# A change to a kernel

A Trainium2 kernel in raw Bass. Each change is traced through the code before it is run; then its result is given, and at the end why.

## The inputs

From the reference program:

~~~python
D_MODEL = 1024
BATCH = 1
SEQ = 512
DEPTH = 1
ROPE_THETA = 500000.0
EPS = 1e-6
Q_BLOCK = 128
A_HEADS = 8
A_KV_HEADS = 2
A_HEAD_DIM = 64
A_ROT_DIM = A_HEAD_DIM // 4
IDX_HEADS = 8
IDX_DIM = 64
IDX_ROT_DIM = IDX_DIM // 4
INDEX_TOPK_MAX = 256
B_HEADS = 8
B_Q_RANK = 256
B_KV_RANK = 128
B_NOPE_DIM = 64
B_ROPE_DIM = 32
B_V_DIM = 64
D_FF = 2816
CONV_WIDTH = 3
A_Q_W = A_HEADS * A_HEAD_DIM
A_KV_W = A_KV_HEADS * A_HEAD_DIM
IDX_Q_W = IDX_HEADS * IDX_DIM
B_OUT_W = B_HEADS * B_V_DIM
IN_SPLITS = [A_Q_W, A_KV_W, A_KV_W, IDX_Q_W, IDX_DIM, IDX_HEADS,
             B_Q_RANK, B_KV_RANK, B_ROPE_DIM, D_MODEL, D_MODEL]
IN_PROJ_W = int(sum(IN_SPLITS))
IN_OFFSETS = [int(o) for o in np.cumsum(IN_SPLITS)[:-1]]
N_META = 16
GRID_W = 64
HEAD_DIM = 64
BLOCK = 128
A_HEADS_2 = 4
NA_ROWS_MAX = 8
NA_COLS = 16
C_HEADS = 8
C_KV_HEADS = 2
WINDOW = 128
T5_BUCKETS = 32
T5_MAX_DIST = 128
N_BRANCH = 3
BRANCH_W = 512
A_COLS = 3 * A_HEADS_2 * 2 * HEAD_DIM
NEG = -1e30
def setup_inputs(seed=0):
    out = dict(first_inputs(seed))
    for name, value in second_inputs(seed + 1).items():
        if name != "x":
            out[name + "_2"] = value
    return out
def setup_inputs(seed=0):
    import zlib
    import numpy as np
    out = dict(_drawn_inputs(seed))
    spreads = {}
    factors = {'norm_mix_g': 3.638,
     'idx_k_norm_g': 4.987,
     'q_a_norm_g': 8.0,
     'kv_a_norm_g': 8.0,
     'norm_ffn_g': 3.201,
     'conv_b': 5.322,
     'lambda_q2_2': 4.402,
     'lambda_k2_2': 8.0,
     'subln_gain_2': 2.935,
     'sink_logits_2': 8.0,
     'norm_ffn2_2': 3.074}
    for name, (base, spread) in spreads.items():
        noise = np.random.default_rng([zlib.crc32(name.encode()), seed]).standard_normal(out[name].shape)
        drawn = base * np.exp(spread * noise) if base else spread * noise
        out[name] = __import__('jax').numpy.asarray(drawn.astype(out[name].dtype))
    for name, factor in factors.items():
        out[name] = (out[name] * factor).astype(out[name].dtype)
    return out
~~~

## The kernel

This version passes the check below. Parts that the changes do not touch are left out, as marked.

~~~python
from contextlib import ExitStack
import math
import numpy as np
import concourse.bass as bass
from concourse import mybir
P = 128
D = 1024
SEQ = 512
META = 16
T = META + SEQ
KT = D // P
D_FF = 2816
F_TILES = D_FF // P
HALF = F_TILES // 2
TOPK = min(256, SEQ // 4)
EPS = 1e-6
# ... lines 17 to 19 left out
LINE = 2 * T - 1
# ... lines 21 to 32 left out
AX = mybir.AxisListType
VECTORS = [("norm_mix_g", 8), ("norm_ffn_g", 8), ("norm_final_g", 8), ("norm_ffn1_2", 8), ("norm_mix_2", 8),
           ("norm_ffn2_2", 8), ("final_norm_2", 8), ("q_a_norm_g", 2), ("kv_a_norm_g", 1), ("subln_gain_2", 1),
           ("idx_k_norm_g", 1)]
GAIN = {}
for _name, _n in VECTORS:
    GAIN[_name] = sum(n for _, n in VECTORS[:len(GAIN)])
N_VEC = sum(n for _, n in VECTORS)
IN1 = dict(a_q=0, a_k=512, a_v=640, i_q=768, i_k=1280, b_cq=1352, b_ckv=1608, b_kr=1736, g_a=1768, g_b=2792)
IN2 = dict(A2q=0, A2k=512, A2v=1024, B2q=1536, B2k=2048, B2v=2560, C2q=3072)
TILES = [(0, META)] + [(META + P * j, P) for j in range(SEQ // P)]
# ... lines 44 to 55 left out
    def turn(period, rot, rows, first=0):
        m = np.zeros((P, P), np.float32)
        f = np.zeros((P, 1), np.float32)
        inv = (np.float32(THETA) ** (-np.arange(0, rot, 2, dtype=np.float32) / np.float32(rot))).astype(np.float32)
        for base in range(first, rows, period):
            for d in range(rot // 2):
                m[base + rot // 2 + d, base + d] = -1.0
                m[base + d, base + rot // 2 + d] = 1.0
                f[base + d] = f[base + rot // 2 + d] = inv[d]
        return m, f
    turn_a, freq_a = turn(64, 16, P)
    turn_b, freq_b = turn(96, 32, 96, first=64)
    square = np.concatenate([np.eye(P, dtype=np.float32), turn_a, turn_b, freq_a, freq_b,
                             columns.astype(np.float32)], axis=1)
    return square, onehot, band
# ... lines 71 to 92 stand in the diff
    return phase[0] == "proj_out" or (phase[0] == "down" and phase[2] == 1)
def norm_events(count, split, summed=False):
    e = {"table_in": 1, "sq_ready": 0 if summed else count, "sq_used": 1 if summed else count, "root_ready": 1,
# ... lines 96 to 102 left out
def share_tiles(items, numbers, places, apart=()):
    tiles = [(n, k) for n in numbers for k in range(items[n][3])]
    at, out = 0, []
# ... lines 106 to 118 left out
def work_of_front():
    items, order, turned = [], [], []
# ... lines 121 to 123 left out
    def dense(n, first=0, end=None):
# ... lines 125 to 197 left out
BRANCHES = ("A2", "B2", "C2")
# ... lines 199 to 203 left out
def work_of_mixers():
    items, order = [], []
# ... lines 206 to 261 left out
    for turn, (name, i) in enumerate(TURNS):
# ... lines 263 to 270 left out
        before = BRANCHES[BRANCHES.index(name) - 1] if name != "A2" else None
# ... lines 272 to 323 left out
def events(phase):
    kind = phase[0]
    if kind == "norm":
        count, _, split = NORMS[phase[1]]
        return 1, norm_events(count, split, phase[1] in SUMMED)
# ... lines 329 to 338 left out
        e.update(s_full=48, scored=units, negm=units, probs=units, rinv=units, o_full=48, o_out=48,
                 o_hi=16, normal=32, pt_full=len(FRONT_TURNED), pt_a=len(FRONT_TURNED), o_low=4, turned=ropes, roped=ropes, rope_step=ropes,
                 cos_done=ropes, y_done=KT, added=KT, topped=4)
        return 1, e
    if kind == "mixers":
# ... lines 344 to 346 left out
        e.update(s_full=count["pair"], meta_scored=32, scored=UNITS, negm=UNITS, probs=UNITS, lam_step=16, mixed=32,
                 pt_full=len(TURNED), pt_a=len(TURNED), meta_full=len(META_TURNED),
                 meta_out=len(META_TURNED), o_low=4, o_full=48, rinv=16 + 64, o_out=48, o_hi=32, normal=64,
                 sink_exp=32, sink_sum=32, squares_in=4, o_root=4, o_rstd=4, o_scaled=4, gate_ready=gates,
                 y_done=branches, added=16, bias_ok=32)
        e.update({f"bias_in{r}": bias_landed(max(b for b in range(80) if b % RING == r)) for r in range(RING)})
        return 1, e
# ... lines 354 to 366 stand in the diff
        self.engine, self.turn = engine, 0
    def enter(self, index):
        self.before, self.turn = {}, 0
        for ph in PHASES[:index]:
# ... lines 371 to 376 stand in the diff
    def loop(self, first, last, body):
        with self.engine.Fori(first, last) as turn:
            self.turn = turn
            body(turn)
        self.turn = 0
    def straight(self, turn, body):
        self.turn = turn
        body(turn)
        self.turn = 0
def item_tiles(phase):
    return (HALF, HALF) if phase[0] == "down" else (KT, KT)
def more_tiles(index):
    for ph in PHASES[index + 1:]:
        if ph[0] in ("prologue", "index", "front", "mixers", "proj_out", "up", "down"):
# ... lines 391 to 397 stand in the diff
            return ctx.enter_context(nc.sbuf_tensor(name, shape, dt))
        def flat(ap):
            return ap.rearrange("p a b -> p (a b)")
        h = sb("h", [P, KT, T])
        xn_hi = sb("xn_hi", [P, KT, T], F32R)
        xn_lo = sb("xn_lo", [P, KT, T], F32R)
        hid_hi = sb("hid_hi", [P, HALF, T], F32R)
        hid_lo = sb("hid_lo", [P, HALF, T], F32R)
        merged = sb("merged", [P, KT, T])
# ... lines 407 to 409 left out
        qbuf = sb("qbuf", [P, 2, T])
        kbuf = sb("kbuf", [P, 2, T])
        vT = sb("vT", [P, T])
# ... lines 413 to 416 left out
        bias = sb("bias", [P, 2, 5, T])
        aux = sb("aux", [P, 7 * SEQ + 32])
        cos_a, sin_a = aux[:, 0:SEQ], aux[:, SEQ:2 * SEQ]
# ... lines 420 to 426 stand in the diff
        stats = sb("stats", [P, 44])
        eye, turn_a, turn_b = const[:, 0:P], const[:, P:2 * P], const[0:96, 2 * P:2 * P + 96]
# ... lines 429 to 447 left out
        tmp = [pt[:, b, :, :].rearrange("p a b -> p (a b)")[:, 0:T] for b in range(2)]
        square_sum = vT[:, :]
        root, rstd = vT[:, :], flat(v_tok[:, :, :])[:, 0:T]
        causal = [bias[:, 1, 1 + j, META:T] for j in range(4)]
        ping, rope_x = bias[:, 0, 0, META:T], bias[:, 1, 0, META:T]
        front_probs = [probs[:, 0, 0:SEQ], probs[:, 1, 0:SEQ], aux[:, 4 * SEQ:5 * SEQ], aux[:, 5 * SEQ:6 * SEQ]]
        front_rows = aux[:, 6 * SEQ:7 * SEQ].rearrange("p (t d) -> p t d", t=4)
# ... lines 455 to 460 stand in the diff
        isc = [bias[:, 0, 1 + j, META:T] for j in range(4)]
        flat_bias = bias[:, :, :, :].rearrange("p a b c -> p (a b c)")
# ... lines 463 to 474 left out
        mx, negm, rowsum, rinv = small[:, 0:2], small[:, 2:4], small[:, 4:6], small[:, 6:8]
        neg_lam, lam = small[:, 10:11], small[:, 12:16]
# ... lines 477 to 483 stand in the diff
        sco = ctx.enter_context(nc.psum_tensor("sco", [P, 4, 512], F32))
        turned_of = [acc[:, 2, :], sco[:, 3, :]]
# ... lines 486 to 493 left out
        S = {name: ctx.enter_context(nc.semaphore(name)) for name in EVENTS}
# ... lines 495 to 500 left out
        dve_setup, out_turned, out_copied, bias_zero, rotary_in = (
            ctx.enter_context(nc.semaphore(s)) for s in
# ... lines 503 to 520 left out
        def span(ap, blk):
            return ap[:, META:T] if blk == 1 else ap.rearrange("p (s n) -> p s n", s=2)
        def banks(ps, first, blk, rows=slice(0, P)):
            return ps[rows, first, 0:SEQ] if blk == 1 else ps[rows, first:first + 2, 0:T // 2]
        def one(ap):
            return ap.rearrange("p a t -> p (a t)")
        def one_col(table3, row, f):
            return table3[:, row, bass.ds(f, 1)]
        def norm_of(name, blk):
# ... lines 530 to 532 left out
                return (lambda k: merged[:, k, :]), cq_hi, cq_lo
            if name == "kv_a_norm_g":
                return (lambda k: merged[:, 2, :]), ckv_hi, ckv_lo
# ... lines 536 to 541 stand in the diff
                return qbuf[0:96, at % 2, META:T], turn_b, cos_b, sin_b, 96
            return (queries_a[at] if kind == "aq" else kbuf[:, at, META:T]), turn_a, cos_a, sin_a, P
        def front_values(u):
# ... lines 545 to 688 left out
                    def turn(i):
                        rows(0, 1, w_out[ph[1]], i * (2 * P), KT)
                        rows(1, 1, w_out[ph[1]], i * (2 * P) + P, KT)
                    n.loop(0, 4, turn)
                elif kind == "up":
                    def turn(i):
                        rows(0, 1, w_up[ph[1]], i * P + ph[2] * HALF * P, KT)
                        rows(1, 1, w_up[ph[1]], i * P + (ph[2] * HALF * P + D_FF), KT)
                        if ph == ("up", 1, 0):
                            copy_row(lines_dram.ap(), line_dram.ap()[1], i, LINE, P)
# ... lines 699 to 703 left out
                    def turn(i):
                        rows(0, 1, w, i * (2 * P), HALF)
                        rows(1, 1, w, i * (2 * P) + P, HALF)
                        if ph == ("down", 1, 0):
                            for head in range(2):
                                copy_row(near_dram.ap(), line_dram.ap()[0, 4:12], i * 2 + head, NEAR, P)
                        elif ph in (("down", 1, 1), ("down", 2, 0)):
                            copy_row(grids_dram.ap(), rpb_dram.ap().rearrange("h r c -> h (r c)"), i + 4 * (ph[1] - 1),
                                     GRID, GRID_W)
# ... lines 713 to 716 left out
            sp.wait_ge(out_done, 64)
        @block.gpsimd
        def _(pool):
# ... lines 720 to 725 stand in the diff
            for s in range(2):
                pool.memset(raw[s][:, :, :], 0.0).then_inc(fills, 1)
            for index, ph in enumerate(PHASES):
                n.enter(index)
                if sums_squares(ph):
# ... lines 731 to 736 stand in the diff
                                ins = pool.tensor_copy(square_sum[:, c0:T], probs[:, s, c0:T])
                            else:
                                ins = pool.tensor_tensor(square_sum[:, c0:T], square_sum[:, c0:T], probs[:, s, c0:T],
                                                         ALU.add)
                            ins.then_inc(S["sq_added"], 1)
                    n.straight(0, lambda i: add(i, True))
                    n.loop(1, 4, add)
                if ph == ("front",):
                    for what, j, *part in FRONT_ORDER:
                        if what == "rope":
                            x, _, cos, _, rows = rope_of(j)
                            pool.wait_ge(S[f"acc_free{j % 2}"], n.at(f"acc_free{j % 2}", k_of_item(j)))
                            pool.wait_ge(S["roped"], n.at("roped", ROPES[j]))
                            pool.tensor_tensor(rope_x[0:rows, :], x, cos[0:rows, :], ALU.mult).then_inc(S["cos_done"], 1)
# ... lines 751 to 754 left out
                        elif what == "turn" and j >= 31 and j % 2 and j + 2 < FRONT_VALUES:
                            for u in (j + 1, j + 2):
                                pool.wait_ge(S["rinv"], n.at("rinv", u + 1))
                                pool.tensor_scalar(front_probs[u % 4], front_probs[u % 4], rinv8[:, u % 8:u % 8 + 1], None,
                                                   ALU.mult).then_inc(S["normal"], 1)
                if ph == ("mixers",):
                    mask = columns.rearrange("p (a c) -> p a c", a=1).to_broadcast([P, NA_ROWS, GRID_W])
                    sums = 0
                    for what, j, *part in ORDER:
# ... lines 764 to 771 left out
                        elif what == "dense" and ITEMS[j][0] == "branch" and part[1] == 4 and ITEMS[j][1] != "A2":
                            sums += 1
                            pool.wait_ge(S["y_done"], n.at("y_done", KT + sums))
                            total = merged[:, ITEMS[j][2], META:T]
                            pool.tensor_tensor(total, total, gate_of[ITEMS[j][2]], ALU.add).then_inc(S["added"], 1)
# ... lines 777 to 783 stand in the diff
                    if x_ready:
# ... lines 785 to 791 stand in the diff
            def squares(count, blk, rows=P):
                for k in range(count):
                    pe.wait_ge(S["sq_ready"], n.at("sq_ready", k + 1))
                    for b, (c, size) in enumerate(segs(blk)):
# ... lines 796 to 801 stand in the diff
            def front():
                def dense(j, first, end):
                    kind, name, at, tiles = FRONT_ITEMS[j]
                    slot, k = j % 2, k_of_item(j)
                    if first == 0:
                        pe.wait_ge(S[f"split{slot}"], n.at(f"split{slot}", k))
                        pe.wait_ge(S[f"acc_free{slot}"], n.at(f"acc_free{slot}", k - 1))
# ... lines 809 to 813 left out
                    xh, xl = {"bq": (cq_hi, cq_lo), "bkv": (ckv_hi, ckv_lo)}.get(
# ... lines 815 to 821 left out
                    if end == tiles:
                        mm.then_inc(S[f"item_done{slot}"], 1)
# ... lines 824 to 1064 left out
            for index, ph in enumerate(PHASES):
                n.enter(index)
                kind = ph[0]
                if kind == "setup":
# ... lines 1069 to 1085 left out
                    for b in range(3):
                        size = min(352, LINE - 352 * b)
# ... lines 1088 to 1115 left out
                elif kind == "index":
                    def turn(i):
                        item(1, 1, KT, P, xn_hi, xn_lo, 1)
                        pe.wait_ge(S["acc_free1"], n.at("acc_free1", 1))
                        pe.wait_ge(S["roped"], n.at("roped", 0))
                        partners(turn_a, qbuf[:, 0, :], P, 0)
                        pe.wait_ge(S["roped"], n.at("roped", 1))
                        for u in range(8):
                            hh, j = divmod(u, 4)
                            if u >= 3:
                                pe.wait_ge(S["relu_ready"], n.at("relu_ready", u - 2))
                            r = slice(64 * hh, 64 * hh + 64)
                            pe.matmul(sco[:, 1 + u % 3, :], qbuf[r, 0, META + P * j:META + P * j + P],
                                      kbuf[r, 1, META:T], start=True, stop=True).then_inc(S["dots_full"], 1)
                    n.loop(0, 4, turn)
                elif kind == "front":
                    front()
                elif kind == "mixers":
# ... lines 1134 to 1143 stand in the diff
                    else:
                        n.straight(0, lambda i: turn(i, "hid_ready" if kind == "down" else "xn_ready"))
                        n.loop(1, turns, turn)
# ... lines 1147 to 1156 left out
        def _(act):
            n = Tally(act)
            def split_hi(slot, k, tiles):
                act.wait_ge(S[f"raw_in{slot}"], n.at(f"raw_in{slot}", 32 * k))
                act.wait_ge(S[f"item_done{slot}"], n.at(f"item_done{slot}", k - 1))
                act.activation(w_hi[slot][:, 0:tiles, :], raw[slot][:, 0:tiles, :], ACT.Copy).then_inc(
                    S[f"hi_ready{slot}"], 1)
            def table_for(func, k=1):
                act.wait_ge(S["table_in"], n.at("table_in", k - 1))
                act.activation(small[0:1, 71:72], small[0:1, 34:35], func).then_inc(S["table_in"], 1)
# ... lines 1167 to 1169 left out
            def norm(name, blk, split_first=False):
                count, rows, split = NORMS[name]
                src, hi, _ = norm_of(name, blk)
                c0 = META if blk == 1 else 0
# ... lines 1174 to 1183 left out
                act.activation(span(root, blk), banks(sco, 2, blk), ACT.Sqrt, scale=1.0 / (count * rows),
                               bias=eps).then_inc(S["root_ready"], 1)
# ... lines 1186 to 1191 left out
            def front(following):
                def take_item(j):
# ... lines 1194 to 1209 left out
                    elif kind == "gate":
# ... lines 1211 to 1214 left out
                        act.activation(gates_a[at] if name == "A1" else gates_b[at], acc[:, slot, :], ACT.Tanh,
                                       scale=0.5).then_inc(free, 1)
# ... lines 1217 to 1391 left out
            for index, ph in enumerate(PHASES):
                n.enter(index)
                kind = ph[0]
                own, following = item_tiles(ph), more_tiles(index)
# ... lines 1396 to 1409 left out
                elif kind == "prologue":
# ... lines 1411 to 1428 left out
                    act.wait_ge(S["acc_free0"], n.at("acc_free0", 3))
                    act.wait_ge(S["acc_free1"], n.at("acc_free1", 2))
                elif kind == "index":
                    def turn(i):
                        take(1, 1, qbuf[:, 0, META:T])
                        split_hi(1, 2, KT)
                        for u in range(8):
                            act.wait_ge(S["dots_full"], n.at("dots_full", u + 1))
                            if u >= 2:
                                act.wait_ge(S["isc_added"], n.at("isc_added", u - 1))
                            act.activation(probs[:, u % 2, 0:SEQ], sco[:, 1 + u % 3, :], ACT.Relu,
                                           scale=0.125).then_inc(S["relu_ready"], 1)
# ... lines 1441 to 1447 left out
                    mixers(following)
                elif kind == "resplit":
# ... lines 1450 to 1456 stand in the diff
                        for s in range(2):
                            if tiles[s]:
                                split_hi(s, 2, tiles[s])
                            if sums_squares(ph):
# ... lines 1461 to 1495 stand in the diff
                act.wait_ge(out_turned, g + 1)
                act.activation(x_tok[:, j, 512 * half:512 * half + 512], acc[:, g % 2, :], ACT.Copy).then_inc(
                    out_copied, 1)
        @block.vector
        def _(dve):
            n = Tally(dve)
            steps = [0]
            def step(ins):
                steps[0] += 1
                ins.then_inc(dve_setup, 1)
                dve.wait_ge(dve_setup, steps[0])
            top_steps = [0]
            def top(ins):
                top_steps[0] += 1
                ins.then_inc(top_step, 1)
# ... lines 1511 to 1521 left out
            def split_lo(slot, k, tiles):
                dve.wait_ge(S[f"hi_ready{slot}"], n.at(f"hi_ready{slot}", k))
                dve.tensor_tensor(w_lo[slot][:, 0:tiles, :], raw[slot][:, 0:tiles, :],
                                  w_hi[slot][:, 0:tiles, :].bitcast(F32), ALU.subtract).then_inc(S[f"split{slot}"], 1)
            def norm(name, blk):
# ... lines 1527 to 1529 left out
                c0 = META if blk == 1 else 0
# ... lines 1531 to 1549 left out
            def rotate(k, x, cos, sin, rows, bank, outs):
# ... lines 1551 to 1557 left out
                for dst in outs:
                    last = dve.tensor_tensor(dst, x[0:rows, META:T], partner[0:rows, :], ALU.add)
# ... lines 1560 to 1643 left out
            def mixers(following):
# ... lines 1645 to 1685 left out
                def mix_maps(pair):
# ... lines 1687 to 1696 left out
                    for to, size, at in ((0, SEQ, META), (SEQ, META, 0)):
                        last = dve.scalar_tensor_tensor(out=first[:, to:to + size], in0=second[:, at:at + size],
# ... lines 1699 to 1794 left out
            for index, ph in enumerate(PHASES):
                n.enter(index)
                kind = ph[0]
                own, following = item_tiles(ph), more_tiles(index)
                if kind == "setup":
                    dve.wait_ge(vec_turned, 3)
                    dve.wait_ge(fills, 4)
# ... lines 1802 to 1807 stand in the diff
                        size = min(352, LINE - 352 * b)
                        last = dve.tensor_scalar(lines_u[:, 352 * b:352 * b + size], sco[0:12, b, 0:size], 8.0, None,
                                                 ALU.mult)
# ... lines 1811 to 1813 left out
                    dve.tensor_scalar(rpb_pad[:, 48:79], rpb_rows, 8.0, None, ALU.mult).then_inc(tables, 1)
# ... lines 1815 to 1863 left out
                elif kind == "index":
                    def turn(i):
                        split_lo(1, 2, KT)
                        rotate(1, qbuf[:, 0, :], cos_a, sin_a, P, 0, [qbuf[:, 0, META:T]])
                        for u in range(8):
                            hh, j = divmod(u, 4)
                            dve.wait_ge(S["relu_ready"], n.at("relu_ready", u + 1))
                            dve.wait_ge(S["isc_added"], n.at("isc_added", max(u - 3, 0)))
                            w = index_w[:, j, bass.ds(i * 2 + hh, 1)]
                            dve.scalar_tensor_tensor(out=isc[j], in0=probs[:, u % 2, 0:SEQ], scalar=w,
                                                     in1=isc[j], op0=ALU.mult, op1=ALU.add).then_inc(
                                S["isc_added"], 1)
# ... lines 1876 to 1878 left out
                elif kind == "front":
                    dve.wait_ge(S["causal_in"], n.at("causal_in", 0))
                    for hh in range(2):
                        dve.tensor_copy(kbuf[64:96, hh, META:T], qbuf[64:96, 1, META:T]).then_inc(rotary_in, 1)
                    front(following)
                elif kind == "mixers":
                    mixers(following)
                elif kind == "resplit":
# ... lines 1887 to 1893 stand in the diff
                    factor = 0.5 if ph != ("down", 1, ph[2] if kind == "down" else 0) else 1.0
                    def turn(i, tiles=own):
                        for s in range(2):
                            dve.wait_ge(S[f"item_done{s}"], n.at(f"item_done{s}", 1))
                            x = span(one(h[:, bass.ds(i * 2 + s, 1), :]), blk)
                            dve.scalar_tensor_tensor(out=x, in0=banks(acc, 2 * s, blk), scalar=factor, in1=x,
# ... lines 1900 to 1941 stand in the diff
    "meta_tokens_2", "t5_table_2", "w_ffn1_in_2", "w_ffn1_out_2", "w_in_2", "lambda_q1_2", "lambda_k1_2",
    "lambda_q2_2", "lambda_k2_2", "natten_rpb_2", "sink_logits_2", "w_branch_2", "w_gate_2", "w_out_2",
# ... lines 1944 to 1950 left out
    arrays.update(c_square=square, c_onehot=onehot, c_band=band)
# ... lines 1952 to 1957 left out
~~~

## The check

Each version is built for the chip and then run in the instruction-level simulator with its race detector on. The run must end, and the outputs must be finite and agree with the reference within bounds. A version can fail by a data race, a semaphore race, a deadlock, NaN or inf, wrong values, a read of memory that it has not written, or a refusal by the build. The simulator fills memory that was never written with NaN and refuses most reads of bytes that still belong to an earlier tile.

## Change 1, to the kernel above

~~~diff
--- before.py
+++ after.py
@@ -71,22 +71,20 @@
 PHASES = [("setup",), ("norm", "norm_mix_g", 1), ("prologue",), ("norm", "idx_k_norm_g", 1), ("norm", "q_a_norm_g", 1),
           ("norm", "kv_a_norm_g", 1), ("rope",), ("index",), ("ready",),
           ("front",), ("resplit", 1), ("proj_out", 1),
-          ("norm", "norm_ffn_g", 1), ("up", 1, 0), ("down", 1, 0), ("up", 1, 1), ("down", 1, 1),
-          ("norm", "norm_final_g", 1),
-          ("norm", "norm_ffn1_2", 2), ("up", 2, 0), ("down", 2, 0), ("up", 2, 1), ("down", 2, 1),
+          ("up", 1, 0), ("down", 1, 0), ("up", 1, 1), ("down", 1, 1),
+          ("up", 2, 0), ("down", 2, 0), ("up", 2, 1), ("down", 2, 1),
           ("norm", "norm_mix_2", 2), ("mixers",), ("resplit", 2), ("proj_out", 2),
-          ("norm", "norm_ffn2_2", 1), ("up", 3, 0), ("down", 3, 0), ("up", 3, 1), ("down", 3, 1),
+          ("up", 3, 0), ("down", 3, 0), ("up", 3, 1), ("down", 3, 1),
           ("norm", "final_norm_2", 1)]
-NORMS = {name: (KT, P, name not in ("norm_final_g", "final_norm_2"))
-         for name in ("norm_mix_g", "norm_ffn_g", "norm_final_g", "norm_ffn1_2", "norm_mix_2", "norm_ffn2_2",
-                      "final_norm_2")}
+NORMS = {name: (KT, P, name != "final_norm_2") for name in ("norm_mix_g", "norm_mix_2", "final_norm_2")}
 NORMS.update(idx_k_norm_g=(1, 64, False), q_a_norm_g=(2, P, True), kv_a_norm_g=(1, P, True))
 def items(n0, n1):
     e = {}
     for s, k in ((0, n0), (1, n1)):
         e.update({f"raw_in{s}": 32 * k, f"hi_ready{s}": k, f"split{s}": k, f"item_done{s}": k, f"acc_free{s}": k})
     return e
-SUMMED = ("norm_ffn_g", "norm_final_g", "norm_mix_2", "norm_ffn2_2", "final_norm_2")
+SUMMED = ("norm_mix_2", "final_norm_2")
+UNSCALED = {("proj_out", 1): GAIN["norm_ffn_g"], ("down", 1, 1): N_VEC, ("proj_out", 2): GAIN["norm_ffn2_2"]}
 def columns_of(phase):
     return 2 if phase == ("up", 2, 0) or phase == ("up", 2, 1) or phase[0:2] == ("down", 2) else 1
 def sums_squares(phase):
@@ -354,13 +352,26 @@
     if kind == "resplit":
         return 1, {"xhi_ready": KT, "xn_ready": KT}
     if kind in ("proj_out", "down"):
-        return 4, {**items(1, 1), **({"sq_ready": 2, "sq_added": 2} if sums_squares(phase) else {})}
+        e = {**items(1, 1), **({"sq_ready": 2, "sq_added": 2} if sums_squares(phase) else {})}
+        if phase in UNSCALED:
+            e.update({"xhi_ready": 2, "xn_ready": 2})
+        if phase == ("down", 1, 1):
+            e.update({"gain_sq_ready": 2, "gain_sq_added": 2})
+        return 4, e
     if kind == "up":
-        e = {**items(1, 1), "hid_hi": 1, "hid_ready": 1}
+        e = {**items(1, 1), "hid_hi": 1, "hid_ready": 1, "silu_ready": 1, "hid_ready_f32": 1}
         if phase[1] == 1:
-            e.update({"conv_last": 2, "conv_mid": 2, "silu_ready": 1, "hid_ready_f32": 1})
+            e.update({"conv_last": 2, "conv_mid": 2, "conv_done": 2})
         return HALF, e
     return 1, {"sq_added": 1} if kind == "setup" else {}
+def events_once(phase):
+    if phase == ("up", 2, 0):
+        return {"table_in": 1, "sums_joined": 1, "sq_used": 2, "root_ready": 2, "rstd_ready": 2, "h_scaled": KT}
+    if phase[0] == "up" and phase[2] == 0:
+        return {"table_in": 1, "sq_used": 1, "root_ready": 1, "rstd_ready": 1}
+    if phase == ("down", 1, 0):
+        return {"meta_z": 1, "meta_hi": 1, "meta_sq": 1, "meta_done": 1}
+    return {}
 ROUNDER = 1.5 * 2.0 ** 23
 class Tally:
     def __init__(self, engine):
@@ -371,6 +382,8 @@
             turns, e = events(ph)
             for name, k in e.items():
                 self.before[name] = self.before.get(name, 0) + turns * k
+            for name, k in events_once(ph).items():
+                self.before[name] = self.before.get(name, 0) + k
         self.turns, self.each = events(PHASES[index])
     def at(self, event, k):
         return self.turn * self.each.get(event, 0) + (self.before.get(event, 0) + k)
@@ -391,7 +404,7 @@
             return item_tiles(ph)
     return 0, 0
 SETUP_LOADS = len(VECTORS) + 4 + 3 + 1 + 5
-EVENTS = sorted({name for ph in PHASES for name in events(ph)[1]})
+EVENTS = sorted({name for ph in PHASES for name in [*events(ph)[1], *events_once(ph)]})
 def build(nc, A, out):
     with ExitStack() as ctx:
         def sb(name, shape, dt=F32):
@@ -420,7 +433,7 @@
         cos_b, sin_b = aux[0:96, 2 * SEQ:3 * SEQ], aux[0:96, 3 * SEQ:4 * SEQ]
         const = sb("const", [P, 3 * P + 2 + GRID_W])
         ones = sb("ones", [P, P])
-        gains = sb("gains", [P, 64])
+        gains = sb("gains", [P, N_VEC + KT])
         conv = sb("conv", [P, 4, 2 * F_TILES])
         small = sb("small", [P, 72])
         index_w = sb("index_w", [P, 4, 8])
@@ -455,6 +468,10 @@
         queries_a = [qbuf[:, 0, META:T], qbuf[:, 1, META:T], aux[:, 2 * SEQ:3 * SEQ], aux[:, 3 * SEQ:4 * SEQ]]
         gates_b = [merged[:, m, META:T] for m in range(KT)]
         gates_a = [*causal[0:3], rope_x, cos_a, sin_a, causal[3], ping]
+        scaled = [qbuf[:, s, :] for s in range(2)]
+        gain_square, gain_sum = [bias[:, 0, s, :] for s in range(2)], bias[:, 0, 2, :]
+        joined_sum, first_root, first_rstd = bias[:, 0, 3, :], bias[:, 0, 4, :], bias[:, 1, 0, :]
+        meta_z, meta_square = (bias[:, 1, 1 + s, 0:KT * META].rearrange("p (k t) -> p k t", k=KT) for s in range(2))
         partner = flat(o_tok[:, :, :])[:, 0:SEQ]
         x_tok = flat(merged[:, :, :])[:, 0:4 * D].rearrange("p (j d) -> p j d", j=4)
         meta_tok = flat(probs[:, :, :])[0:META, 0:D]
@@ -477,7 +494,7 @@
         sinks, max8 = small[:, 16:24], small[:, 26:34]
         mx4, negm4, rowsum8, rinv8 = stats[:, 0:4], stats[:, 4:8], stats[:, 8:16], stats[:, 16:24]
         sink_exp8, o_squares, o_root, o_rstd = stats[:, 24:32], stats[:, 32:36], stats[:, 36:40], stats[:, 40:44]
-        eps = small[:, 34:35]
+        eps, eps_squared = small[:, 34:35], small[:, 35:36]
         posq_i, posq = small[:, 36:40].bitcast(I32), small[:, 40:44]
         table = small[0:32, 48:60]
         acc = ctx.enter_context(nc.psum_tensor("acc", [P, 4, 512], F32))
@@ -536,6 +553,8 @@
             if not NORMS[name][2]:
                 return (lambda k: h[:, k, :]), (lambda k: h[:, k, :]), None
             return (lambda k: h[:, k, :]), xn_hi, xn_lo
+        def merged_tile(phase_number, k):
+            return k if phase_number == 1 else 4 + k if k < KT - 1 else 0
         def rope_of(n):
             kind, _, at, _ = FRONT_ITEMS[n]
             if kind == "bq":
@@ -720,6 +739,7 @@
             n = Tally(pool)
             pool.memset(ones[:, :], 1.0).then_inc(fills, 1)
             pool.memset(vec_rows, 0.0).then_inc(fills, 1)
+            pool.memset(eps_squared, EPS * EPS)
             pool.memset(eps, EPS).then_inc(fills, 1)
             pool.memset(square_sum, 0.0).then_inc(S["sq_added"], 1)
             pool.memset(rpb_pad, NEG).then_inc(fills, 1)
@@ -731,6 +751,15 @@
                     c0 = META if columns_of(ph) == 1 else 0
                     def add(i, first=False):
                         for s in range(2):
+                            if ph == ("down", 1, 1):
+                                pool.wait_ge(S["gain_sq_ready"], n.at("gain_sq_ready", s + 1))
+                                pool.wait_ge(S["gain_sq_added"], n.at("gain_sq_added", s))
+                                if first and s == 0:
+                                    ins = pool.tensor_copy(gain_sum[:, META:T], gain_square[s][:, META:T])
+                                else:
+                                    ins = pool.tensor_tensor(gain_sum[:, META:T], gain_sum[:, META:T],
+                                                             gain_square[s][:, META:T], ALU.add)
+                                ins.then_inc(S["gain_sq_added"], 1)
                             pool.wait_ge(S["sq_ready"], n.at("sq_ready", s + 1))
                             pool.wait_ge(S["sq_added"], n.at("sq_added", s))
                             if first and s == 0:
@@ -777,7 +806,7 @@
         @block.tensor
         def _(pe):
             n = Tally(pe)
-            def item(slot, k, tiles, m, xh, xl, blk, x_ready=None):
+            def item(slot, k, tiles, m, xh, xl, blk, x_ready=None, place=lambda t: t):
                 pe.wait_ge(S[f"split{slot}"], n.at(f"split{slot}", k))
                 pe.wait_ge(S[f"acc_free{slot}"], n.at(f"acc_free{slot}", k - 1))
                 for t in range(tiles):
@@ -785,7 +814,7 @@
                         pe.wait_ge(S[x_ready], n.at(x_ready, t + 1 - tiles))
                     for w, x in ((w_hi, xh), (w_hi, xl), (w_lo, xh)):
                         for b, (c, size) in enumerate(segs(blk)):
-                            mm = pe.matmul(acc[0:m, 2 * slot + b, 0:size], w[slot][:, t, 0:m], x[:, t, c:c + size],
+                            mm = pe.matmul(acc[0:m, 2 * slot + b, 0:size], w[slot][:, t, 0:m], x[:, place(t), c:c + size],
                                            start=(t == 0 and w is w_hi and x is xh),
                                            stop=(t == tiles - 1 and w is w_lo))
                 mm.then_inc(S[f"item_done{slot}"], 1)
@@ -796,6 +825,18 @@
                         mm = pe.matmul(sco[:, 2 + b, 0:size], ones[0:rows, :], probs[0:rows, k % 2, c:c + size],
                                        start=(k == 0), stop=(k == count - 1))
                     mm.then_inc(S["sq_used"], 1)
+            def sums(number):
+                if number == 2:
+                    pe.wait_ge(S["sums_joined"], n.at("sums_joined", 1))
+                    pe.matmul(sco[:, 2, :], ones[:, :], joined_sum[:, META:T], start=True, stop=True)
+                    pe.matmul(sco[:, 3, 0:META], ones[:, :], gain_sum[:, 0:META], start=True, stop=True).then_inc(
+                        S["sq_used"], 1)
+                    pe.matmul(sco[:, 1, :], ones[:, :], square_sum[:, META:T], start=True, stop=True).then_inc(
+                        S["sq_used"], 1)
+                else:
+                    pe.wait_ge(S["sq_added"], n.at("sq_added", 0))
+                    pe.matmul(sco[:, 2, :], ones[:, :], square_sum[:, META:T], start=True, stop=True).then_inc(
+                        S["sq_used"], 1)
             def partners(matrix, x, rows, bank):
                 pe.matmul(sco[0:rows, bank, 0:SEQ], matrix[0:rows, 0:rows], x[0:rows, META:T], start=True,
                           stop=True).then_inc(S["turned"], 1)
@@ -1134,10 +1175,14 @@
                     mixers()
                 elif kind in ("proj_out", "up", "down"):
                     blk = columns_of(ph)
-                    tiles, xh, xl = (HALF, hid_hi, hid_lo) if kind == "down" else (KT, xn_hi, xn_lo)
+                    tiles, xh, xl = (KT, xn_hi, xn_lo) if kind == "up" else (item_tiles(ph)[0], hid_hi, hid_lo)
+                    def place(t):
+                        return merged_tile(ph[1], t) if kind == "proj_out" else t
                     def turn(i, x_ready=None):
-                        item(0, 1, tiles, P, xh, xl, blk, x_ready=x_ready)
-                        item(1, 1, tiles, P, xh, xl, blk)
+                        item(0, 1, tiles, P, xh, xl, blk, x_ready=x_ready, place=place)
+                        if x_ready and kind == "up":
+                            sums(ph[1])
+                        item(1, 1, tiles, P, xh, xl, blk, place=place)
                     turns = HALF if kind == "up" else 4
                     if kind == "up" and ph[2] == 1:
                         n.loop(0, turns, turn)
@@ -1450,7 +1495,8 @@
                     c0 = META
                     for k in range(KT):
                         act.wait_ge(S["added"], n.at("added", k + 1 - KT))
-                        act.activation(xn_hi[:, k, c0:T], merged[:, k, c0:T], ACT.Copy).then_inc(S["xhi_ready"], 1)
+                        act.activation(hid_hi[:, merged_tile(ph[1], k), c0:T], merged[:, k, c0:T], ACT.Copy).then_inc(
+                            S["xhi_ready"], 1)
                 elif kind in ("proj_out", "down"):
                     blk = columns_of(ph)
                     def turn(i, tiles=own):
@@ -1461,35 +1507,66 @@
                                 c0 = META if blk == 1 else 0
                                 act.wait_ge(S[f"acc_free{s}"], n.at(f"acc_free{s}", 1))
                                 act.wait_ge(S["sq_added"], n.at("sq_added", 0))
+                                if ph == ("down", 1, 1):
+                                    act.wait_ge(S["gain_sq_added"], n.at("gain_sq_added", 0))
+                                    act.activation(gain_square[s][:, c0:T], one(h[:, bass.ds(i * 2 + s, 1), c0:T]),
+                                                   ACT.Square, scale=gains[:, bass.ds(i * 2 + (GAIN["norm_final_g"] + s), 1)]
+                                                   ).then_inc(S["gain_sq_ready"], 1)
                                 act.activation(probs[:, s, c0:T], one(h[:, bass.ds(i * 2 + s, 1), c0:T]),
                                                ACT.Square).then_inc(S["sq_ready"], 1)
+                            if ph in UNSCALED:
+                                act.activation(one(xn_hi[:, bass.ds(i * 2 + s, 1), META:T]),
+                                               one(h[:, bass.ds(i * 2 + s, 1), META:T]), ACT.Identity,
+                                               scale=gains[:, bass.ds(i * 2 + (UNSCALED[ph] + s), 1)]).then_inc(
+                                    S["xhi_ready"], 1)
+                    if ph == ("down", 1, 0):
+                        act.wait_ge(S["meta_z"], n.at("meta_z", 1))
+                        act.activation(xn_hi[:, :, 0:META], meta_z, ACT.Copy).then_inc(S["meta_hi"], 1)
+                        act.activation(meta_square, h[:, :, 0:META], ACT.Square).then_inc(S["meta_sq"], 1)
                     n.loop(0, 3, turn)
                     n.straight(3, lambda i: turn(i, following))
                 elif kind == "up":
                     blk = columns_of(ph)
                     c0 = META if blk == 1 else 0
-                    def turn(i, tiles=own):
+                    def roots():
+                        table_for(ACT.Sqrt)
+                        act.wait_ge(S["sq_used"], n.at("sq_used", 1))
+                        act.wait_ge(S["rstd_ready"], n.at("rstd_ready", 0))
+                        if ph[1] == 2:
+                            act.activation(root[:, META:T], sco[:, 2, :], ACT.Sqrt, scale=1.0 / D, bias=eps_squared)
+                            act.activation(root[:, 0:META], sco[:, 3, 0:META], ACT.Sqrt, scale=1.0 / D, bias=eps).then_inc(
+                                S["root_ready"], 1)
+                            act.wait_ge(S["sq_used"], n.at("sq_used", 2))
+                            act.activation(first_root[:, META:T], sco[:, 1, :], ACT.Sqrt, scale=1.0 / D, bias=eps).then_inc(
+                                S["root_ready"], 1)
+                        else:
+                            act.activation(root[:, META:T], sco[:, 2, :], ACT.Sqrt, scale=1.0 / D, bias=eps).then_inc(
+                                S["root_ready"], 1)
+                    def turn(i, tiles=own, first=False):
+                        split_hi(0, 2, tiles[0])
+                        if first:
+                            roots()
                         if ph[1] == 1:
                             for s in range(2):
                                 f = i + (ph[2] * HALF + s * F_TILES)
-                                act.wait_ge(S[f"item_done{s}"], n.at(f"item_done{s}", 1))
-                                act.activation(kbuf[:, s, META:T], acc[:, 2 * s, 0:SEQ], ACT.Identity,
+                                if s == 1:
+                                    split_hi(1, 2, tiles[1])
+                                act.wait_ge(S[f"acc_free{s}"], n.at(f"acc_free{s}", 1))
+                                act.activation(kbuf[:, s, META:T], scaled[s][:, META:T], ACT.Identity,
                                                scale=one_col(conv, 2, f), bias=one_col(conv, 3, f)).then_inc(
                                     S["conv_last"], 1)
-                                split_hi(s, 2, tiles[s])
+                            act.wait_ge(S["conv_done"], n.at("conv_done", 1))
+                            act.activation(vT[:, META:T], kbuf[:, 0, META:T], ACT.Silu).then_inc(S["silu_ready"], 1)
+                        else:
                             act.wait_ge(S["acc_free0"], n.at("acc_free0", 1))
-                            act.activation(vT[:, META:T], kbuf[:, 0, META:T], ACT.Silu).then_inc(S["silu_ready"], 1)
-                            act.wait_ge(S["hid_ready_f32"], n.at("hid_ready_f32", 1))
-                        else:
-                            act.wait_ge(S["item_done0"], n.at("item_done0", 1))
-                            act.wait_ge(S["acc_free1"], n.at("acc_free1", 0))
-                            act.activation(span(vT[:, :], blk), banks(acc, 0, blk), ACT.Silu).then_inc(S["acc_free0"], 1)
-                            for s in range(2):
-                                split_hi(s, 2, tiles[s])
-                            act.wait_ge(S["acc_free1"], n.at("acc_free1", 1))
+                            act.activation(vT[:, c0:T], scaled[0][:, c0:T], ACT.Silu).then_inc(S["silu_ready"], 1)
+                            split_hi(1, 2, tiles[1])
+                        act.wait_ge(S["hid_ready_f32"], n.at("hid_ready_f32", 1))
                         act.activation(one(hid_hi[:, bass.ds(i, 1), c0:T]), tmp[0][:, c0:T], ACT.Copy).then_inc(
                             S["hid_hi"], 1)
-                    n.loop(0, HALF - 1, turn)
+                    if ph[2] == 0:
+                        n.straight(0, lambda i: turn(i, own, True))
+                    n.loop(1 - ph[2], HALF - 1, turn)
                     n.straight(HALF - 1, lambda i: turn(i, following))
             for g in range(8):
                 j, half = divmod(g, 2)
@@ -1802,6 +1879,8 @@
                     step(dve.tensor_copy(gains[:, 0:N_VEC], acc[:, 3, 0:N_VEC]))
                     g = GAIN["subln_gain_2"]
                     step(dve.tensor_scalar(gains[:, g:g + 1], gains[:, g:g + 1], 1.0 - LAM_INIT, None, ALU.mult))
+                    ga, gb = GAIN["norm_final_g"], GAIN["norm_ffn1_2"]
+                    step(dve.tensor_tensor(gains[:, N_VEC:N_VEC + KT], gains[:, ga:ga + KT], gains[:, gb:gb + KT], ALU.mult))
                     step(dve.tensor_copy(conv[:, :, :],
                                          sco[:, 3, 0:256].rearrange("p (w f) -> p w f", w=4)[:, :, 0:2 * F_TILES]))
                     for b in range(3):
@@ -1887,7 +1966,8 @@
                     c0 = META
                     for k in range(KT):
                         dve.wait_ge(S["xhi_ready"], n.at("xhi_ready", k + 1))
-                        dve.tensor_tensor(xn_lo[:, k, c0:T], merged[:, k, c0:T], xn_hi[:, k, c0:T].bitcast(F32),
+                        m = merged_tile(ph[1], k)
+                        dve.tensor_tensor(hid_lo[:, m, c0:T], merged[:, k, c0:T], hid_hi[:, m, c0:T].bitcast(F32),
                                           ALU.subtract).then_inc(S["xn_ready"], 1)
                 elif kind in ("proj_out", "down"):
                     blk = columns_of(ph)
@@ -1900,42 +1980,96 @@
                                                      op0=ALU.mult, op1=ALU.add).then_inc(S[f"acc_free{s}"], 1)
                             if tiles[s]:
                                 split_lo(s, 2, tiles[s])
+                            if ph in UNSCALED:
+                                at = bass.ds(i * 2 + s, 1)
+                                dve.wait_ge(S["xhi_ready"], n.at("xhi_ready", s + 1))
+                                dve.scalar_tensor_tensor(out=one(xn_lo[:, at, META:T]), in0=one(h[:, at, META:T]),
+                                                         scalar=gains[:, bass.ds(i * 2 + (UNSCALED[ph] + s), 1)],
+                                                         in1=one(xn_hi[:, at, META:T]).bitcast(F32), op0=ALU.mult,
+                                                         op1=ALU.subtract).then_inc(S["xn_ready"], 1)
+                    if ph == ("down", 1, 0):
+                        g = GAIN["norm_ffn1_2"]
+                        dve.tensor_tensor(meta_z, h[:, :, 0:META],
+                                          gains[:, g:g + KT].rearrange("p (k t) -> p k t", t=1).to_broadcast([P, KT, META]),
+                                          ALU.mult).then_inc(S["meta_z"], 1)
+                        dve.wait_ge(S["meta_hi"], n.at("meta_hi", 1))
+                        dve.tensor_tensor(xn_lo[:, :, 0:META], meta_z, xn_hi[:, :, 0:META].bitcast(F32), ALU.subtract)
+                        dve.wait_ge(S["meta_sq"], n.at("meta_sq", 1))
+                        dve.tensor_reduce(gain_sum[:, 0:META], meta_square.rearrange("p k t -> p t k"), AX.X,
+                                          ALU.add).then_inc(S["meta_done"], 1)
+                    if ph == ("down", 2, 0):
+                        dve.wait_ge(S["h_scaled"], n.at("h_scaled", 0))
                     n.loop(0, 3, turn)
                     n.straight(3, lambda i: turn(i, following))
                 elif kind == "up":
                     blk = columns_of(ph)
                     c0 = META if blk == 1 else 0
-                    def turn(i, tiles=own):
-                        if ph[1] == 1:
-                            for s in range(2):
+                    def reciprocals():
+                        dve.wait_ge(S["root_ready"], n.at("root_ready", 1))
+                        dve.reciprocal(rstd[:, c0:T], root[:, c0:T]).then_inc(S["rstd_ready"], 1)
+                        dve.wait_ge(S["rstd_ready"], n.at("rstd_ready", 1))
+                    def join_sums():
+                        dve.wait_ge(S["meta_done"], n.at("meta_done", 0))
+                        dve.wait_ge(S["gain_sq_added"], n.at("gain_sq_added", 0))
+                        dve.wait_ge(S["sq_added"], n.at("sq_added", 0))
+                        dve.scalar_tensor_tensor(out=joined_sum[:, META:T], in0=square_sum[:, META:T], scalar=eps,
+                                                 in1=gain_sum[:, META:T], op0=ALU.mult, op1=ALU.add).then_inc(
+                            S["sums_joined"], 1)
+                    def scale(s):
+                        dve.wait_ge(S[f"item_done{s}"], n.at(f"item_done{s}", 1))
+                        dve.tensor_tensor(span(scaled[s], blk), banks(acc, 2 * s, blk), span(rstd, blk), ALU.mult).then_inc(
+                            S[f"acc_free{s}"], 1)
+                    def turn(i, tiles=own, first=False, stream=False):
+                        if first:
+                            if ph[1] == 2:
+                                join_sums()
+                            split_lo(0, 2, tiles[0])
+                            reciprocals()
+                        for s in range(2):
+                            scale(s)
+                            if s or not first:
+                                split_lo(s, 2, tiles[s])
+                            if ph[1] == 1:
                                 f = i + (ph[2] * HALF + s * F_TILES)
-                                y = kbuf[:, s, :]
+                                y, u = kbuf[:, s, :], scaled[s]
                                 dve.wait_ge(S["conv_last"], n.at("conv_last", s + 1))
-                                dve.scalar_tensor_tensor(out=y[:, META + 1:T], in0=acc[:, 2 * s, 0:SEQ - 1],
+                                dve.scalar_tensor_tensor(out=y[:, META + 1:T], in0=u[:, META:T - 1],
                                                          scalar=one_col(conv, 1, f), in1=y[:, META + 1:T],
                                                          op0=ALU.mult, op1=ALU.add).then_inc(S["conv_mid"], 1)
                                 dve.wait_ge(S["conv_mid"], n.at("conv_mid", s + 1))
-                                dve.scalar_tensor_tensor(out=y[:, META + 2:T], in0=acc[:, 2 * s, 0:SEQ - 2],
+                                dve.scalar_tensor_tensor(out=y[:, META + 2:T], in0=u[:, META:T - 2],
                                                          scalar=one_col(conv, 0, f), in1=y[:, META + 2:T],
-                                                         op0=ALU.mult, op1=ALU.add).then_inc(S[f"acc_free{s}"], 1)
-                                split_lo(s, 2, tiles[s])
-                            dve.wait_ge(S["silu_ready"], n.at("silu_ready", 1))
+                                                         op0=ALU.mult, op1=ALU.add).then_inc(S["conv_done"], 1)
+                        if stream:
+                            dve.scalar_tensor_tensor(out=one(h[:, bass.ds(i - 1, 1), META:T]),
+                                                     in0=one(h[:, bass.ds(i - 1, 1), META:T]),
+                                                     scalar=gains[:, bass.ds(i + (GAIN["norm_final_g"] - 1), 1)],
+                                                     in1=first_rstd[:, META:T], op0=ALU.mult, op1=ALU.mult).then_inc(
+                                S["h_scaled"], 1)
+                        dve.wait_ge(S["silu_ready"], n.at("silu_ready", 1))
+                        if ph[1] == 1:
+                            dve.wait_ge(S["conv_done"], n.at("conv_done", 2))
+                        else:
                             dve.wait_ge(S["acc_free1"], n.at("acc_free1", 1))
-                            dve.tensor_tensor(tmp[0][:, META:T], vT[:, META:T], kbuf[:, 1, META:T], ALU.mult).then_inc(
-                                S["hid_ready_f32"], 1)
-                        else:
-                            split_lo(0, 2, tiles[0])
-                            dve.wait_ge(S["acc_free0"], n.at("acc_free0", 1))
-                            dve.wait_ge(S["item_done1"], n.at("item_done1", 1))
-                            dve.wait_ge(S["hid_ready"], n.at("hid_ready", 0))
-                            dve.tensor_tensor(span(tmp[0], blk), span(vT[:, :], blk), banks(acc, 2, blk), ALU.mult).then_inc(
-                                S["acc_free1"], 1)
-                            split_lo(1, 2, tiles[1])
+                        other = kbuf[:, 1, :] if ph[1] == 1 else scaled[1]
+                        dve.tensor_tensor(tmp[0][:, c0:T], vT[:, c0:T], other[:, c0:T], ALU.mult).then_inc(
+                            S["hid_ready_f32"], 1)
+                        if first and ph[1] == 2:
+                            dve.wait_ge(S["root_ready"], n.at("root_ready", 2))
+                            dve.reciprocal(first_rstd[:, META:T], first_root[:, META:T]).then_inc(S["rstd_ready"], 1)
+                            dve.wait_ge(S["rstd_ready"], n.at("rstd_ready", 2))
                         dve.wait_ge(S["hid_hi"], n.at("hid_hi", 1))
                         dve.tensor_tensor(one(hid_lo[:, bass.ds(i, 1), c0:T]), tmp[0][:, c0:T],
                                           one(hid_hi[:, bass.ds(i, 1), c0:T]).bitcast(F32), ALU.subtract).then_inc(
                             S["hid_ready"], 1)
-                    n.loop(0, HALF - 1, turn)
+                    start = 0
+                    if ph[2] == 0:
+                        n.straight(0, lambda i: turn(i, own, True))
+                        start = 1
+                    if ph == ("up", 2, 0):
+                        n.loop(1, 1 + KT, lambda i: turn(i, own, False, True))
+                        start = 1 + KT
+                    n.loop(start, HALF - 1, turn)
                     n.straight(HALF - 1, lambda i: turn(i, following))
 _FLOATS = [name for name, _ in VECTORS] + [
     "x", "w_in", "w_uq", "w_uk", "w_uv", "w_branch_a", "w_branch_b", "w_out", "w_up", "conv_w", "conv_b", "w_down",
~~~

### Trace

1. Hunks in order.
   - PHASES drops four norm phases. NORMS and SUMMED shrink, and UNSCALED maps three phases to gain offsets.
   - `events` adds xhi_ready/xn_ready, gain_sq_ready/gain_sq_added, silu_ready, hid_ready_f32 and conv_done. `events_once` adds counts made once per phase, and Tally and EVENTS include them.
   - `gains` becomes N_VEC + KT wide. New views lie on `qbuf` (scaled) and `bias` (gain_square, gain_sum, joined_sum, first_root, first_rstd, meta_z, meta_square). `eps_squared` takes small[:, 35:36], and `merged_tile` is added.
   - Pool: the eps_squared memset and the gain_sum accumulation.
   - PE: `place` in item, the new `sums` (sco banks 1, 2, 3), and proj_out operands taken from hid_hi/hid_lo.
   - ACT: resplit into hid_hi; gain squares, xn_hi and meta work in proj_out/down; `roots` and a new order in up.
   - DVE: the gain product, hid_lo in resplit, xn_lo, meta work, `join_sums`, `scale`, and the stream that rescales h.

2. Space and sizes. N_VEC = 7*8 + 2 + 1 + 1 + 1 = 61, so `gains` has 69 columns, five more than before (20 bytes per partition). Slice 61:69 fits. UNSCALED[("down",1,1)] + i*2 + s runs from 61 to 68. `small` column 35 lies between eps (34) and posq_i (36), and no printed view takes it. meta_z needs 8*16 = 128 of T = 528 columns. All of these are in bounds.

3. Algebra. For up 2 the product of both norms is h·gf·g2 / sqrt(mean((h·gf)²) + eps·(mean(h²) + eps)). `join_sums` gives square_sum·eps + gain_sum, and the Sqrt uses scale 1/D with bias eps_squared = EPS². These agree. Meta columns skip the first norm: meta_z = h·g2, the sum is of plain squares, and the bias is eps. That is consistent. The gain product `gains[:, N_VEC:N_VEC + KT]` follows two `step` calls that each wait for themselves, so its inputs have landed.

4. merged_tile. For phase 1 it is k, 0 to 7. For phase 2, k = 0 gives 4, k = 6 gives 10 and k = 7 gives 0. HALF = 11 holds all of them, and PE reads with the same function through `place`. Whether mixers still use those hid tiles during resplit is in left-out lines.

5. xn_ready counts. proj_out 1, turn 0, tile 0: `n.at("xn_ready", 1 - 8)` is before + (-7), and before already holds resplit's 8. That makes the first resplit tile enough for tile 0. In up 1, before holds proj_out's 4·2 = 8 more, so tile t waits for increment t+1, and turn i with s writes tile 2i + s in that order. Tile 7 waits for all eight. The counts fit.

6. Does proj_out overwrite xn_hi under its own matmuls? It now reads hid_hi and hid_lo, so writing xn_hi[META:T] is disjoint. In down(1,0) the meta writes hit columns 0:META, while up 1 reads META:T only. On DVE, `xn_lo[:, :, 0:META]` follows the wait on meta_hi, which ACT raises after waiting for meta_z, so meta_z is complete when DVE reads it.

7. DVE read-after-write in up. The Trainium skill's VectorE page says the drain does not make a same-engine read safe. After `scale(s)`, the conv path reads scaled[s] only after conv_last s+1, which ACT raises after acc_free{s}. That is a chain through scale's own increment. The second conv op waits conv_mid, and the product waits conv_done 2 or acc_free1. rstd is waited at rstd_ready 1, and first_rstd at rstd_ready 2. Each one is covered.

8. Deadlock in the first turn of up 2? DVE: join_sums, then split_lo(0,2), then root_ready. ACT: split_hi(0,2), which needs item_done0 1, then roots. PE: item 0, which needs the earlier split, then `sums`, which needs sums_joined, then item 1. join_sums needs only meta_done, gain_sq_added and sq_added from earlier phases. No cycle appears.

9. Buffers in `sums(2)` against `roots`. The views are `square_sum = vT[:, :]` and `root, rstd = vT[:, :], ...`, so square_sum and root are the same bytes. PE issues, in order:
   - matmul to sco bank 2 from joined_sum;
   - matmul to sco bank 3 from gain_sum[:, 0:META], which raises sq_used to before + 1;
   - `pe.matmul(sco[:, 1, :], ones[:, :], square_sum[:, META:T], ...)`, which raises it to before + 2.

   Does ACT hold its write of root until the third has read? ACT: `act.wait_ge(S["sq_used"], n.at("sq_used", 1))`, then the rstd_ready 0 wait (an earlier phase), then `act.activation(root[:, META:T], sco[:, 2, :], ACT.Sqrt, ...)`. The wait for sq_used 2 stands after both root writes, before first_root.

10. With numbers: when sq_used reaches before + 1, the third matmul may only be starting to stream its 512 columns of vT[:, 16:528]. ACT is then free to write vT[:, 16:528]. Could another wait order them? sums_joined precedes all three matmuls. root_ready is raised by ACT later, and PE waits on no ACT event between its second and third matmul. The Trainium skill says engines run in parallel and are ordered only by semaphores. PE's in-order completion orders the third matmul after the second, not before ACT's write. The read and the write are unordered.

11. The other up phases: for numbers 1 and 3 the single matmul reads square_sum and raises sq_used 1 itself, so ACT's root write follows that read. DVE's join_sums read of square_sum precedes sums_joined, so it is ordered before ACT's write. Only up(2,0) is exposed.

12. Remaining places. Bank use in `sums` is disjoint from what ACT reads: bank 1 is written while bank 2 is read, so no bank conflict arises. h streaming in turns 1 to 8 rewrites tile i-1 from 0 to 7, after ACT's reads of h ended through xhi_ready and the Pool sums. down(2,0) waits h_scaled, whose before is 8. The bias views against mixer bias loads depend on left-out lines.

13. Weighing. One fault is firm: in ("up", 2, 0) ACT overwrites vT as root while PE's third matmul may still read it as square_sum. A race detector would report this on any schedule, since no semaphore chain links the two. Its possible effect on first_rstd values comes second. Nothing found earlier in the phase order stops the run. The forecast is a data race on vT.

Verdict before the run: it fails with a data race (chance of passing: 4 in 100).

### Result

The version failed with a data race.

~~~text
RaceCondition: Single-core race (core 0)
WRITE(vT) without proper synchronization with prior op READ(vT) which is PE instruction #3584, but this WRITE is only synchronized with PE instructions through #3583.
Prior Instruction I-4823 :  PE Matmult out=[dt.float32@sco_set+512:[[2048, 128], [1, 512]]] in=[dt.float32@vT_set+16:[[528, 128], [1, 512]], dt.float32@ones_set:[[128, 128], [1, 128]]] start_tensor_calc=True stop_tensor_calc=True tile_size=(128, 128) tile_position=(0, 0)  update:S[sq_used]++1
Current Instruction I-11619 : ACT Activation wait:S[rstd_ready]>=5 out=[dt.float32@vT_set+16:[[528, 128], [1, 512]]] in=[dt.float32@sco_set+1024:[[2048, 128], [1, 512]], dt.float32@small_set+35:[[72, 128], [1, 1]], 0.0009765625, 0] func=ActivationFunctionType.Sqrt 
~~~

## Trying a fix

Steps 9 and 10 found this fault. PE #3584 is the third matmul of `sums(2)`: it writes `sco_set+512` (bank 1) and reads `vT_set+16` as `square_sum`. ACT's I-11619, reading `sco_set+1024` (bank 2), writes those bytes as `root`, covered only through #3583, the second matmul.

~~~diff
--- before.py
+++ after.py
@@ -1531,5 +1531,5 @@
                     def roots():
                         table_for(ACT.Sqrt)
-                        act.wait_ge(S["sq_used"], n.at("sq_used", 1))
+                        act.wait_ge(S["sq_used"], n.at("sq_used", 2 if ph[1] == 2 else 1))
                         act.wait_ge(S["rstd_ready"], n.at("rstd_ready", 0))
                         if ph[1] == 2:
~~~

In ("up", 2, 0) ACT now writes `root` only after `sq_used` counts the third matmul's read of `vT`. PE waits for nothing from ACT between its three matmuls, so no cycle arises, and `events_once` already counts two increments. Phases 1 and 3 still wait for one. The later wait for 2 becomes redundant. The main risk is a second fault in the reuse of `bias` or the `hid` tiles around the mixers, which rests on left-out lines. Chance of passing: 80 in 100.

The patched version passed the check.

The run confirms that waiting for the second `sq_used` increment removes the reported race and that no other fault shows in the simulator; the patched version was not run on a chip. The patch cures the fault. ACT's first Sqrt has to wait for that read. The second writes `root[:, 0:META]`, which the third matmul does not read, but it stands behind the first in ACT's queue. The forecast's worry about `bias` and the `hid` tiles rested on left-out lines; the check found nothing there.

## Why change 1 failed

The deciding rule is that a write must be ordered after every earlier read of its bytes, under whatever name they are read. Where one count is all that orders it, that count must cover the last such read. The Trainium skill's page "Trainium Architecture — The Big Picture" says that engines run in parallel unless a semaphore orders them, and it calls unsynced access a real hazard.

Before the change `norm_ffn1_2` was not in SUMMED, so its `norm_events` counted one `sq_used` per tile, and `squares` read `probs`, not vT. For a summed norm the phase counted a single increment. The change put two sums under one event in ("up", 2, 0), and the first increment no longer stood for the last read.

A chip could feed root values into the bank 1 sums, giving a wrong `first_rstd` (not run).

The trace in hindsight. Steps 9 and 10 decided it: they named vT, the third matmul, the too-early `sq_used` wait and the ACT write. Step 11 rightly kept the fault to ("up", 2, 0).

Recounted and holding: N_VEC 56 + 5 = 61, `gains` 69 wide, UNSCALED index up to 61 + 6 + 1 = 68, `merged_tile` values 4, 10 and 0 within 11, `xn_ready` needing all eight for tile 7, meta 8 * 16 = 128.

Steps 4 and 12 left mixer use of the hid tiles and the bias loads to left-out lines; the patched version's pass leaves no simulator objection there. The same pass covers steps 7 and 8 in the simulator only. No second fault was named; the possible wrong `first_rstd` is an effect of the same race.

To carry over. When one early semaphore count releases a writer while a later instruction of the producing queue still reads, list every alias of the written buffer (here `root` and `square_sum`, both vT) and check that the awaited count covers the last read, or that another wait orders the write after it.
